# A change to a kernel

A Trainium2 kernel in Tile for eight cores. Each change is traced through the code before it is run; then its result is given, and at the end why.

## The inputs

From the reference program:

~~~python
D_MODEL = 2048
BATCH = 1
SEQ = 256
DEPTH = 2
N_MIXERS = 2
N_A_LAYERS = (DEPTH + 1) // 2
N_B_LAYERS = DEPTH // 2
DA_HEAD_DIM = 128
DA_HEADS = D_MODEL // (2 * DA_HEAD_DIM)
SW_HEAD_DIM = 64
SW_HEADS = D_MODEL // SW_HEAD_DIM
SW_KV_HEADS = SW_HEADS // 8
SW_GROUP = SW_HEADS // SW_KV_HEADS
SW_QKV_WIDTH = (SW_HEADS + 2 * SW_KV_HEADS) * SW_HEAD_DIM
WINDOW = 128
Q_BLOCK = 128
D_FF = 4 * D_MODEL
ROPE_THETA = 10000.0
LN_EPS = 1e-5
ALPHA = (2 * DEPTH) ** 0.25
BETA = (8 * DEPTH) ** -0.25
N_MOD = 6
kernel_name = "hybrid_diffattn_swa_sink_deepnorm_adaln"
_drawn_inputs = setup_float32
def setup_float32(seed: int = 0) -> dict:
    key = jax.random.key(0)
    ks = jax.random.split(key, 24)
    f32 = jnp.float32
    def nrm(k, shape, s):
        return jax.random.normal(k, shape, f32) * s
    D = D_MODEL
    return {
        "x": nrm(ks[0], (BATCH, SEQ, D), 1.0),
        "c": nrm(ks[1], (BATCH, D), 1.0),
        "w_ada": nrm(ks[2], (DEPTH, D, N_MOD * D), 0.2 * D ** -0.5),
        "b_ada": nrm(ks[3], (DEPTH, N_MOD * D), 0.02),
        "ln_mix_g": 1.0 + nrm(ks[4], (DEPTH, D), 0.02),
        "ln_mix_b": nrm(ks[5], (DEPTH, D), 0.02),
        "ln_mlp_g": 1.0 + nrm(ks[6], (DEPTH, D), 0.02),
        "ln_mlp_b": nrm(ks[7], (DEPTH, D), 0.02),
        "w_up": nrm(ks[8], (DEPTH, D, D_FF), D ** -0.5),
        "w_down": nrm(ks[9], (DEPTH, D_FF, D), BETA * D_FF ** -0.5),
        "a_w_qkv": nrm(ks[10], (N_A_LAYERS, D, 3 * D), D ** -0.5),
        "a_w_o": nrm(ks[11], (N_A_LAYERS, D, D), BETA * D ** -0.5),
        "a_lambda_q1": nrm(ks[12], (N_A_LAYERS, DA_HEAD_DIM), 0.1),
        "a_lambda_k1": nrm(ks[13], (N_A_LAYERS, DA_HEAD_DIM), 0.1),
        "a_lambda_q2": nrm(ks[14], (N_A_LAYERS, DA_HEAD_DIM), 0.1),
        "a_lambda_k2": nrm(ks[15], (N_A_LAYERS, DA_HEAD_DIM), 0.1),
        "a_subln_g": 1.0 + nrm(ks[16], (N_A_LAYERS, 2 * DA_HEAD_DIM), 0.02),
        "b_w_qkv": nrm(ks[17], (N_B_LAYERS, D, SW_QKV_WIDTH), D ** -0.5),
        "b_b_qkv": nrm(ks[18], (N_B_LAYERS, SW_QKV_WIDTH), 0.02),
        "b_sinks": nrm(ks[19], (N_B_LAYERS, SW_HEADS), 0.5),
        "b_w_o": nrm(ks[20], (N_B_LAYERS, D, D), BETA * D ** -0.5),
        "b_b_o": nrm(ks[21], (N_B_LAYERS, D), 0.02),
    }
def setup_float32(seed=0):
    import zlib
    import numpy as np
    out = dict(_drawn_inputs(seed))
    spreads = {}
    factors = {'a_lambda_q2': 3.091,
     'a_lambda_k2': 3.1,
     'a_subln_g': 22.42,
     'b_b_qkv': 7.227,
     'b_sinks': 8.0,
     'b_b_o': 3.819}
    for name, (base, spread) in spreads.items():
        noise = np.random.default_rng([zlib.crc32(name.encode()), seed]).standard_normal(out[name].shape)
        drawn = base * np.exp(spread * noise) if base else spread * noise
        out[name] = __import__('jax').numpy.asarray(drawn.astype(out[name].dtype))
    for name, factor in factors.items():
        out[name] = (out[name] * factor).astype(out[name].dtype)
    return out
def setup_inputs():
    return {k: jnp.asarray(v).astype(jnp.bfloat16) for k, v in setup_float32(0).items()}
~~~

## The kernel

This version passes the check below. Parts that the changes do not touch are left out, as marked.

~~~python
import math
import numpy as np
import ml_dtypes
from concourse import mybir, bass
F32 = mybir.dt.float32
BF = mybir.dt.bfloat16
ALU = mybir.AluOpType
ACT = mybir.ActivationFunctionType
AX = mybir.AxisListType.X
EPS = 1e-5
ALPHA = 4.0 ** 0.25
D = 2048
# ... lines 13 to 56 left out
def kernel(tc, ins, outs):
# ... lines 58 to 66 left out
    with (
        tc.sbuf_pool(name="w", bufs=13) as wp,
        tc.sbuf_pool(name="c", bufs=1) as cp,
        tc.sbuf_pool(name="t", bufs=2) as tp,
        tc.sbuf_pool(name="z", bufs=3) as zp,
        tc.sbuf_pool(name="res", bufs=3) as rp,
        tc.sbuf_pool(name="pay", bufs=1) as payp,
        tc.psum_pool(name="mm", bufs=4) as pm,
        tc.psum_pool(name="ax", bufs=2) as px,
        tc.psum_pool(name="sc", bufs=2) as psc,
        tc.manual_schedule(engines={mybir.EngineType.PE, mybir.EngineType.Pool, mybir.EngineType.DVE, mybir.EngineType.Activation, mybir.EngineType.SP}),
    ):
# ... lines 79 to 113 left out
        def throttled(i):
            if len(queue) >= WINDOW:
                tc.add_manual_dep(i.ins, queue[-WINDOW].ins.name, SYNC, reason="throttle")
            queue.append(i)
        W = {}
        def load(srcs, shape, key):
# ... lines 120 to 122 left out
            for a0 in range(4):
                for n, (s, c0, c1) in enumerate(srcs):
                    sl = slice(a0 * part, a0 * part + part)
# ... lines 126 to 147 left out
        def load_rest():
# ... lines 149 to 163 left out
                  (bqv[:, :, bass.ds((sp // 2) * 64 + 2304, 64)], 64, 128)], 256, ("kv1",))
            load([(bqv[:, :, bass.ds(sp * 256, 256)], 0, 256)], 256, ("q1",))
            load_ada(1, 2)
            load([(kview(ins["b_w_o"][0]), 0, 256)], 256, ("wo", 1))
            load_ada(1, 4)
            load_ada(1, 3)
            throttled(nc.sync.dma_start(out=csu[:], in_=table[:, NB:NB + 256]))
            load_mlp_up(1)
            load_ada(1, 5)
            load_mlp_down(1)
        ident = cst[:, 0:128]
        perm_a = cst[:, 128:256]
        wmask = cst[:, 256:512]
        causal = cst[:, 384:512]
        tCA, tSA = cst[:, 512:768], cst[:, 768:1024]
        perm_b = cst[:, 1024:1152]
        dup = cst[:, 1152:1280]
        duprot = cst[:, 1280:1408]
        tCB, tSB = cst[:, 1408:1664], cst[:, 1664:1920]
        warm = cp.tile([128, 4], F32, name="warm")
        nc.vector.memset(warm[:], 0.0)
        ones = cp.tile([128, 128], BF, name="ones")
        nc.vector.memset(ones[:], 1.0)
        onesd = cp.tile([128, 2], BF, name="onesd")
        nc.vector.memset(onesd[:], 1.0 / D)
        epst = cp.tile([128, 1], F32, name="epst")
        nc.vector.memset(epst[:], EPS)
        pc = px.tile([128, 1024], BF, name="pc", tag="ax")
        nc.tensor.transpose(pc[:, 0:16], crow[:], ident[0:16, 0:16])
        cact = cp.tile([128, 16], BF, name="cact")
        nc.scalar.activation(cact[:], pc[:, 0:16], ACT.Silu)
        nc.scalar.preload_act_table_set("natural_log_exp_and_others")
        xT = cp.tile([128, 2, 2, 128], BF, name="xT")
        p = pm.tile([128, 2, 2, 128], BF, name="ptx", tag="mm")
        for h in range(2):
            for j in range(2):
                nc.tensor.transpose(p[:, h, j, :], xo[:, h, j * 128:j * 128 + 128], ident)
        nc.vector.tensor_copy(xT[:], p[:])
        pt = px.tile([128, 1024], BF, name="pt", tag="ax")
        for j in range(2):
            nc.tensor.transpose(pt[:, 12 * j:12 * j + 12], rowa[:, 128 * j:128 * j + 128], ident[0:12, 0:12])
        cola = cp.tile([128, 2, 12], F32, name="cola")
        nc.vector.tensor_copy(cola[:].rearrange("p a b -> p (a b)"), pt[:, 0:24])
        def ada_b(l, s):
            return cola[:, :, 6 * l + s]
# ... lines 209 to 217 stand in the diff
            def finish():
                m = cp.tile([128, 2], F32, name=f"mod{l}{s}")
                if s in (1, 2, 4, 5):
                    nc.vector.scalar_tensor_tensor(m[:], p[:, 0:2], 1.0, ada_b(l, s), ALU.add, ALU.add)
                else:
                    nc.vector.tensor_tensor(m[:], p[:, 0:2], ada_b(l, s), ALU.add)
                mod[l, s] = m
            return finish
        HOLDS = [
            (("qkv0", 1, 0), ("h", 0, 1)),
            (("up", 0, 0, 0), ("o", 0, 0)),
            (("up", 0, 1, 0), ("o", 0, 1)),
            (("up", 0, 2, 0), ("u", 0, 0)),
            (("up", 0, 3, 0), ("u", 0, 1)),
            (("ada", 1, 0, 2), ("r", 0, 0)),
            (("kv1", 3), ("v", 0, 0)),
            (("ada", 1, 3, 0), ("o", 1, 0)),
            (("up", 1, 1, 0), ("u", 1, 0)),
        ]
        def dest(shape, name, dt=BF):
            return cp.tile(shape, dt, name=name)
        shared = {}
        distinct = []
        for h in range(2):
            bo = dest([128, 8, 256], f"bo{h}")
            wd = 264 if h == 0 else 260
            bu = dest([128, 8, wd], f"bu{h}")
            br = dest([128, 8, 64], f"br{h}")
            shared["h", 0, h] = bu[:, :, 0:256]
            shared["res", 1, h] = br[:]
            for l in range(2):
                shared["o", l, h] = shared["r", l, h] = bo[:]
                shared["f", 1, h, l] = bu[64 * l:64 * l + 64, :, 0:256]
                shared["r", 2, h, l] = bo[:, :, 128 * l:128 * l + 128]
                shared["u", l, h] = shared["v", l, h] = bu[:]
                shared["su", l, h] = shared["sv", l, h] = bu[:, :, wd - 4:wd]
            distinct += [bo, bu, br]
        xwarm = dest([128, 8, 4], "xwarm", F32)
        xgate = dest([128, 8, 2], "xgate", F32)
        shared["warm"], shared["gate"] = xwarm[:], xgate[:]
        distinct += [xwarm, xgate]
        with tc.collective(replica_groups=GROUPS, shared_outs=[t[:] for t in distinct], sems=NSEM) as cc:
            sems = list(cc.sems)
            def send(key, src, **kw):
                d = shared[key]
                s = sems.pop()
                cc.remote_dma_broadcast_einops(d, src, remote_sem=s, **kw)
# ... lines 265 to 272 left out
            for h in range(2):
                pay = payp.tile([128, 264], BF, name="payh", tag=f"pay{h}")
                for j in range(2):
                    ev["h", 0, h] = nc.vector.tensor_scalar(pay[:, 128 * j:128 * j + 128], xT[:, h, j, :], mod[0, 1][:, j:j + 1], mod[0, 0][:, j:j + 1], ALU.mult, ALU.add)
                send(("h", 0, h), pay[:, 0:256], **AG)
            load_rest()
            small_loads_c()
            def columns(rows, n, name):
                pt = px.tile([128, 1024], BF, name="pt" + name, tag="ax")
                for j in range(2):
                    nc.tensor.transpose(pt[:, n * j:n * j + n], rows[:, 128 * j:128 * j + 128], ident[0:n, 0:n])
# ... lines 284 to 293 left out
            nc.vector.tensor_tensor(lpf[:], colb[:, 0, 0:2], colb[:, 1, 0:2], ALU.mult)
            pl = px.tile([128, 512], F32, name="pl", tag="ax")
# ... lines 296 to 301 left out
            nc.vector.tensor_scalar(gsub[:], colb[:, :, 2], 1.0 - lam_init, None, ALU.mult)
            res = {}
            qk, vtok, q1, v1, z, st, hid, ab_up = {}, {}, {}, {}, {}, {}, {}, {}
# ... lines 305 to 307 left out
            def qkv0(h):
                d = shared["h", 0, h]
                for m in range(2):
                    qs = tp.tile([128, 2, 128], BF, name="qs", tag="qs", bufs=4)
                    p = pm.tile([128, 2, 128], F32, name="pqk", tag="mm")
# ... lines 313 to 315 left out
                    nc.scalar.activation(qs[:], p[:], ACT.Copy, scale=scale_a if m == 0 else 1.0)
                    rot0[h, m] = qs
                    yield
                pv = pm.tile([128, 512], F32, name="pv", tag="mm")
# ... lines 320 to 322 left out
                nc.scalar.copy(vt[:], pv[:, 0:256])
                vtok[h] = vt
                yield
            def rope0(h, m):
                hs = slice(h * 128, h * 128 + 128)
                qs = rot0[h, m]
                pr = pm.tile([128, 2, 128], F32, name="prot", tag="mm")
                nc.tensor.matmul(pr[:], perm_a, qs[:], start=True, stop=True)
                t1 = tp.tile([128, 2, 128], BF, name="t1", tag=f"t1{m}")
                t2 = tp.tile([128, 2, 128], BF, name="t2", tag=f"t2{m}")
                nc.vector.tensor_tensor(t1[:], qs[:], tCA[:, hs].unsqueeze(1).to_broadcast([128, 2, 128]), ALU.mult)
                nc.vector.tensor_tensor(t2[:], pr[:], tSA[:, hs].unsqueeze(1).to_broadcast([128, 2, 128]), ALU.mult)
                if m == 0:
                    qk[h] = (t1, t2)
                else:
                    nc.vector.tensor_tensor(k0[:, :, hs], t1[:], t2[:], ALU.add)
            def attn0(h):
                nk = h + 1
                ks = slice(0, 128 * nk)
                s = psc.tile([128, 2, 256], F32, name="s", tag="s")
                for c in range(2):
                    for n in range(2):
                        nc.tensor.matmul(s[:, c, ks], qk[h][n][:, c, :], k0[:, c, ks], start=(n == 0), stop=False)
                    nc.tensor.matmul(s[:, c, h * 128:h * 128 + 128], ident, causal, start=False, stop=True)
                mx = tp.tile([128, 2], F32, name="mx")
                nc.vector.tensor_reduce(mx[:], s[:, 0:2, ks], AX, ALU.max, negate=True)
                e = tp.tile([128, 2, 256], BF, name="e", tag="e")
                sm = tp.tile([128, 2], F32, name="sm")
                for c in range(2):
                    nc.scalar.activation(e[:, c, ks], s[:, c, ks], ACT.Exp, bias=mx[:, c:c + 1], accum_out=sm[:, c:c + 1])
                yield
                rc = tp.tile([128, 3], F32, name="rc")
                nc.vector.reciprocal(rc[:, 0:2], sm[:])
                nc.vector.tensor_scalar(rc[:, 2:3], rc[:, 1:2], nlam[:], None, ALU.mult)
                a = tp.tile([128, 256], BF, name="a")
                nc.vector.tensor_scalar(a[:, ks], e[:, 0, ks], rc[:, 0:1], None, ALU.mult)
                nc.vector.scalar_tensor_tensor(a[:, ks], e[:, 1, ks], rc[:, 2:3], a[:, ks], ALU.mult, ALU.add)
                pt_ = px.tile([128, 1024], BF, name="pat", tag="ax")
                for b in range(nk):
                    nc.tensor.transpose(pt_[:, b * 128:b * 128 + 128], a[:, b * 128:b * 128 + 128], ident)
                aT = tp.tile([128, 256], BF, name="aT")
                nc.vector.tensor_copy(aT[:, ks], pt_[:, ks])
                yield
                po = pm.tile([128, 512], F32, name="po", tag="mm")
                for b in range(nk):
                    nc.tensor.matmul(po[:, 0:256], aT[:, b * 128:b * 128 + 128], vtok[b][:], start=(b == 0), stop=(b == nk - 1))
                sq = tp.tile([128, 256], BF, name="sq")
                rs = tp.tile([128, 1], F32, name="rs")
                nc.scalar.activation(sq[:], po[:, 0:256], ACT.Square, scale=1.0 / 16.0, accum_out=rs[:])
                nc.scalar.activation(rs[:], rs[:], ACT.Ln, bias=epst[:])
                nc.scalar.activation(rs[:], rs[:], ACT.Exp, scale=-0.5)
                on = tp.tile([128, 256], BF, name="on")
                nc.scalar.activation(on[:], po[:, 0:256], ACT.Copy, scale=rs[:])
                yield
                pt_ = px.tile([128, 1024], BF, name="pot", tag="ax")
                o = tp.tile([128, 2, 128], BF, name="o")
                for j in range(2):
                    nc.tensor.transpose(pt_[:, j * 128:j * 128 + 128], on[:, j * 128:j * 128 + 128], ident)
                for j in range(2):
                    ev["o", 0, h] = nc.vector.tensor_scalar(o[:, j, :], pt_[:, j * 128:j * 128 + 128], gsub[:, j:j + 1], None, ALU.mult)
                send(("o", 0, h), o[:].rearrange("p a b -> p (a b)"), **AG)
                yield
            spare = []
            def heat(n):
                if not spare:
# ... lines 388 to 407 stand in the diff
                d = shared["v", 0, h][:, :, 0:2 * wd].rearrange("p r (j t) -> p r j t", j=2)
                q1[h] = [None, None]
                def project(n):
                    p = pm.tile([128, 130], F32, name="pq1", tag="mm")
                    w = W["q1",] if n < 2 else W["kv1",]
                    c0 = 128 * n if n < 2 else 0
                    for k in range(16):
                        nc.tensor.matmul(p[:, 0:wd], w[:, k, c0:c0 + 128], d[:, k // 2, k % 2, 0:wd], start=(k == 0), stop=(k == 15))
                    return p
                def centre(n, p):
                    if h == 0:
                        nc.vector.tensor_tensor(ab_q[:, n, :], p[:, 128:130], abq_bias[:, n, :], ALU.add)
                    t = tp.tile([128, 128], F32, name=f"tq{n}", tag=("tup", "rup", "tq")[n])
                    nc.vector.scalar_tensor_tensor(t[:], st["v", 0, h][:, 0:128], ab_q[:, n, 0:1], p[:, 0:128], ALU.mult, ALU.subtract)
                    return t
                def normalize(n, t):
                    nc.vector.tensor_tensor(t[:], t[:], st["v", 0, h][:, 128:256], ALU.mult)
                    qs = tp.tile([128, 128], BF, name=f"qs1{n}")
                    nc.scalar.activation(qs[:], t[:], ACT.Identity, bias=ab_q[:, n, 1:2], scale=-1.0)
                    return qs
                def rope_q(n, qs):
                    pr = px.tile([128, 128], F32, name="prq", tag="ax")
                    nc.tensor.matmul(pr[:], perm_b, qs[:], start=True, stop=True)
                    t1 = tp.tile([128, 128], BF, name="t11", tag=f"t1{n}")
                    t2 = tp.tile([128, 128], BF, name="t21", tag=f"t2{n}")
                    nc.vector.tensor_tensor(t1[:], qs[:], tCB[:, hs], ALU.mult)
                    nc.vector.tensor_tensor(t2[:], pr[:], tSB[:, hs], ALU.mult)
                    q1[h][n] = (t1, t2)
                def rope_k(kv):
# ... lines 437 to 449 stand in the diff
                    kv = normalize(2, centre(2, p2))
                    yield
                    add_k(*rope_k(kv))
                    yield
                    p0 = project(0)
                    yield
                    p1 = project(1)
                    yield
                    qs0 = normalize(0, centre(0, p0))
                    rope_q(0, qs0)
                    yield
                else:
                    p0 = project(0)
                    yield
                    tk, t0 = centre(2, p2), centre(0, p0)
                    kv = normalize(2, tk)
                    qs0 = normalize(0, t0)
                    yield
                    tt = rope_k(kv)
                    rope_q(0, qs0)
                    add_k(*tt)
                    yield
                    p1 = project(1)
                    yield
                qs1 = normalize(1, centre(1, p1))
                yield
                rope_q(1, qs1)
# ... lines 477 to 490 stand in the diff
                    sm = tp.tile([128, 2], F32, name=f"sm{m}")
# ... lines 492 to 499 stand in the diff
                    nc.vector.tensor_tensor(es[:], nm[:], sinkf[:, c], ALU.add)
# ... lines 501 to 512 stand in the diff
                    nc.vector.tensor_scalar(e[:, 0, ks], e[:, 0, ks], sm[:, 0:1], None, ALU.mult)
                    if m == 0 or h == 1:
# ... lines 515 to 532 stand in the diff
                        po = psc.tile([128, 2, 256], F32, name="s", tag="s")[:, 0, 0:128]
                    else:
# ... lines 535 to 541 stand in the diff
            def small(shape, name):
                return cp.tile(shape, F32, name=name)
            aff = {}
            def affine(kind, l, g, b, gate, ml, s_sc, s_sh):
                ab = cp.tile([128, 2, 2], BF, name=f"ab{kind}{l}")
# ... lines 547 to 557 stand in the diff
                    nc.vector.tensor_tensor(ab[:, :, 1], t[:], mod[ml, s_sh][:], ALU.add)
# ... lines 559 to 574 stand in the diff
                zt = zp.tile([128, 2, 128], BF, name="z")
                zz = tp.tile([128, 2, 128], BF, name="zz")
                for j in range(2):
# ... lines 578 to 584 stand in the diff
                    nc.vector.tensor_copy(pay[:, :, 128:130], ab[:])
                ps = px.tile([128, 512], F32, name="pst", tag="ax")
                for q, src in ((0, zt), (1, zz)):
                    for j in range(2):
                        nc.tensor.matmul(ps[:, q:q + 1], src[:, j, :], onesd[:, 0:1], start=(j == 0), stop=(j == 1))
                hi = whole[:, 2 * wd:2 * wd + 2]
                nc.vector.tensor_copy(hi, ps[:, 0:2])
                ev[kind, l, h] = nc.vector.tensor_tensor(whole[:, 2 * wd + 2:2 * wd + 4], ps[:, 0:2], hi, ALU.subtract)
                send((kind, l, h), whole, **AG)
                yield
            def rstd_of(mean, name):
                nv = tp.tile([128, 1], F32, name="nv" + name)
                nc.vector.tensor_scalar(nv[:], mean[:, 0:1], mean[:, 0:1], mean[:, 1:2], ALU.mult, ALU.subtract)
                rs = tp.tile([128, 1], F32, name="rs" + name)
                nc.scalar.activation(rs[:], nv[:], ACT.Ln, bias=epst[:], scale=-1.0)
                nc.scalar.activation(rs[:], rs[:], ACT.Exp, scale=-0.5)
                return rs
            def stats(kind, l, h):
                d = shared["s" + kind, l, h]
                ss = tp.tile([128, 2], F32, name="ss")
                nc.vector.tensor_reduce(ss[:], d.rearrange("p r (a f) -> p f r a", a=2), mybir.AxisListType.XY, ALU.add)
                rs = rstd_of(ss, "t")
                dg = tp.tile([128, 3, 128], BF, name="dg")
                nc.vector.tensor_scalar(dg[:, 0, :], ident, ss[:, 0:1], None, ALU.mult)
                yield
                nc.vector.tensor_scalar(dg[:, 1, :], ident, rs[:], None, ALU.mult)
                nc.vector.scalar_tensor_tensor(dg[:, 2, :], ident, rs[:], dg[:, 1, :], ALU.mult, ALU.subtract)
                yield
                ps = px.tile([128, 512], F32, name="pst2", tag="ax")
                nc.tensor.matmul(ps[:, 0:256], ones[:], dg[:, 0:2, :], start=True, stop=False)
                nc.tensor.matmul(ps[:, 128:256], ones[:], dg[:, 2, :], start=False, stop=True)
                t = zp.tile([128, 256], F32, name="st")
                nc.scalar.copy(t[:], ps[:, 0:256])
                st[kind, l, h] = t
                yield
            def residual(kind, l, h, nkey, ga, ba):
                s_ = st[kind, l, h]
                t = tp.tile([128, 2, 128], F32, name="rt", tag="rt")
                r = rp.tile([128, 2, 128], F32, name="res", tag="res")
                nc.vector.tensor_tensor(t[:], z[kind, l, h][:], s_[:, 0:128].unsqueeze(1).to_broadcast([128, 2, 128]), ALU.subtract)
                nc.vector.tensor_tensor(t[:], t[:], s_[:, 128:256].unsqueeze(1).to_broadcast([128, 2, 128]), ALU.mult)
# ... lines 626 to 632 stand in the diff
                    nc.vector.tensor_scalar(r[:], src, m, None, ALU.mult)
                else:
                    nc.vector.scalar_tensor_tensor(r[:], src, m, add, ALU.mult, ALU.add)
                return r
            def wo(l, h):
                d = shared["o", l, h].rearrange("p r (j t) -> p r j t", j=2)
                p = pm.tile([128, 2, 256], F32, name="pwo", tag="mm")
                for j in range(2):
                    for k in range(16):
                        nc.tensor.matmul(p[:, j, 0:128], W["wo", l][:, k, j * 128:j * 128 + 128], d[:, k // 2, k % 2, :], start=(k == 0), stop=(k == 15))
                    yield
                yield from push("u", l, h, p)
            def up(l, h, lag=1, flush=(), split=(), halves=()):
                wd = 130 if h == 0 else 128
                d = shared["u", l, h][:, :, 0:2 * wd].rearrange("p r (j t) -> p r j t", j=2)
                if h == 0:
                    hid[l] = cp.tile([128, 8, 256], BF, name="hid")
                    ab_up[l] = small([128, 8, 2], f"abup{l}")
                s_, done = None, 0
                def finish(n, t):
                    nc.vector.tensor_tensor(t[:], t[:], s_[:, 128:256], ALU.mult)
                    r = tp.tile([128, 128], F32, name="rup")
                    nc.scalar.activation(r[:], t[:], ACT.Relu, bias=ab_up[l][:, n, 1:2], scale=-1.0)
                    nc.scalar.activation(hid[l][:, n, h * 128:h * 128 + 128], r[:], ACT.Square)
                ps, ts = {}, {}
                def evac(n):
                    if h == 0:
                        nc.vector.tensor_copy(ab_up[l][:, n, :], ps[n][:, 128:130])
                    if n:
                        finish(n - 1, ts[n - 1])
                    ts[n] = tp.tile([128, 128], F32, name="tup")
                    nc.vector.scalar_tensor_tensor(ts[n][:], s_[:, 0:128], ab_up[l][:, n, 0:1], ps[n][:, 0:128], ALU.mult, ALU.subtract)
                    if n == 7:
                        finish(7, ts[7])
                for n in range(8):
                    w = W["up", l, n // 2]
                    c0 = (n % 2) * 128
                    ps[n] = p = pm.tile([128, 512], F32, name="pup", tag="mm")
                    for k in range(16):
                        nc.tensor.matmul(p[:, 0:wd], w[:, k, c0:c0 + 128], d[:, k // 2, k % 2, 0:wd], start=(k == 0), stop=(k == 15))
                        if k == 7 and n in halves:
                            yield
                    if n in split:
                        yield
                    if n >= lag:
                        s_ = st["u", l, h]
# ... lines 679 to 683 left out
            def down0(h):
                src = cp.tile([128, 8, 256], BF, name=f"dsrc{h}")
                for g in range(4):
                    w = W["dn", 0, g]
                    for f in range(4):
                        if f % 2 == 0:
                            p = pm.tile([128, 2, 128], F32, name="pdn", tag="mm")
                        for k in range(8):
                            nc.tensor.matmul(p[:, f % 2, :], w[:, k, f * 128:f * 128 + 128], hid[0][:, k, h * 128:h * 128 + 128], start=(k == 0), stop=(k == 7))
                        if f % 2:
                            dst = src[:, 2 * g + f // 2, :]
# ... lines 695 to 697 left out
                            else:
                                nc.scalar.copy(dst, s_)
                            if (g, f) == (3, 3):
                                send(("r", 0, h), src[:], **A2A)
                            yield
            def fold0(h):
                d = shared["r", 0, h]
                p = pm.tile([128, 2, 128], F32, name="pfold", tag="mm")
# ... lines 706 to 709 left out
            def resend(h):
                r = res["t", 1, h]
                src = cp.tile([128, 8, 2, 2, 16], BF, name=f"rsrc{h}")
                for j in range(2):
                    v = r[:, j, :].rearrange("p (s t) -> p s t", s=8)
                    nc.vector.tensor_copy(src[:, :, 0, j, :], v)
                    nc.vector.tensor_tensor(src[:, :, 1, j, :], v, src[:, :, 0, j, :], ALU.subtract)
                send(("res", 1, h), src[:].rearrange("p s a j t -> p s (a j t)"), **A2A)
            def down1(h):
# ... lines 719 to 724 left out
                def evac(q):
# ... lines 726 to 729 left out
                    if q % 2:
                        ev["last"] = nc.vector.tensor_scalar(dst, s_, gt, None, ALU.mult)
                    else:
                        nc.scalar.activation(dst, s_, ACT.Copy, scale=gt)
                    if c == 7:
                        send(("r", 2, h, half), whole[:, half].rearrange("p s t c -> p s (t c)"), **A2A)
                for q in range(16):
# ... lines 737 to 740 left out
                    ps[q] = p = pm.tile([128, 128], F32, name="pdl", tag="mm")[:]
# ... lines 742 to 749 left out
            def rows1():
                pr = pm.tile([128, 512], F32, name="prow", tag="mm")
                nc.tensor.matmul(pr[:], sel8, row8[:].rearrange("p a b -> p (a b)"), start=True, stop=True)
                nc.scalar.copy(grow[:].rearrange("p a b -> p (a b)"), pr[:])
                nc.vector.tensor_copy(grpf[:], csu[:, 0:128])
            sel8 = csu[0:8, 128:256]
            grpf = small([128, 128], "grpf")
            def tail(h):
                dr = shared["res", 1, h].rearrange("p c (a j t) -> p a j t c", a=2, j=2)
                rst = tp.tile([128, 2, 2, 128], BF, name="rst")
# ... lines 760 to 762 left out
                for j in range(2):
# ... lines 764 to 769 left out
                    sp_ = tp.tile([128, 2], F32, name=f"sfp{j}")
                    junk = tp.tile([128, 128], BF, name="junk")
                    nc.scalar.activation(junk[:], p, ACT.Square, accum_out=sp_[:, 1:2])
                    nc.vector.tensor_reduce(sp_[:, 0:1], p, AX, ALU.add)
                    ps.append(p)
                    sums.append(sp_)
                    yield
                pg = px.tile([128, 512], F32, name="pg", tag="ax")
                for j in range(2):
                    nc.tensor.matmul(pg[:, 0:2], grpf[:], sums[j][:], start=(j == 0), stop=(j == 1))
                mean = tp.tile([128, 2], F32, name="meanf")
                nc.vector.tensor_copy(mean[:], pg[:, 0:2])
                t = [tp.tile([128, 128], F32, name=f"tf{j}") for j in range(2)]
                def scale(j):
                    nc.vector.scalar_tensor_tensor(t[j][:], ps[j], mean[:, 0:1], grow[:, 0, 128 * j:128 * j + 128], ALU.subtract, ALU.mult)
                rs = rstd_of(mean, "f")
                scale(0)
                scale(1)
                fo = tp.tile([128, 256], BF, name="fo")
                for j in range(2):
                    nc.vector.scalar_tensor_tensor(fo[:, 128 * j:128 * j + 128], t[j][:], rs[:], grow[:, 1, 128 * j:128 * j + 128], ALU.mult, ALU.add)
# ... lines 791 to 798 left out
            def go(g, n=99):
                for _ in range(n):
                    if next(g, g) is g:
                        break
            qa, qb, aa, ab_ = qkv0(0), qkv0(1), attn0(0), attn0(1)
            go(qa, 1)
            go(qb, 1)
# ... lines 806 to 808 left out
            go(qb, 1)
            go(qa)
            go(aa, 1)
            rope0(1, 0)
            go(qb)
            go(aa, 1)
            rope0(1, 1)
            go(aa, 1)
            go(ab_, 1)
            go(aa)
            ada(0, 2)
            go(ab_, 1)
            go(ab_, 1)
            for h in range(2):
                res["u", 0, h] = rp.tile([128, 2, 128], F32, name="res", tag="res")
                nc.vector.tensor_scalar(res["u", 0, h][:], xT[:, h], ALPHA, None, ALU.mult)
            ada(0, 4)
            go(ab_)
            ada(0, 3)
            affine("u", 0, mix_g[0], mix_b[0], mod[0, 2], 0, 4, 3)
            wa, wb = wo(0, 0), wo(0, 1)
            go(wa, 3)
            go(wa)
            go(wb)
            colc = columns(rowc, 6, "c")
            mlp_g, mlp_b = [[colc[:, :, 2 * n + l] for l in range(2)] for n in range(2)]
            abq_bias = cp.tile([128, 3, 2], F32, name="abqb")
            nc.vector.memset(abq_bias[:], 0.0)
            nc.vector.tensor_copy(abq_bias[:, 0:2, 1], colc[:, :, 4])
            nc.vector.tensor_copy(abq_bias[:, 2:3, 1], colc[:, 0:1, 5])
            nsink = cp.tile([128, 4], F32, name="nsink")
            nc.vector.tensor_scalar(nsink[:], sink[:], -1.0, None, ALU.mult)
            sinkf = cp.tile([128, 4], F32, name="sinkf")
            nc.vector.tensor_copy(sinkf[:], sink[:])
            ga0 = scaled("a", mix_g[0], ALPHA)
            ba0 = scaled("b", mix_b[0], ALPHA)
            ua, ub = up(0, 0), up(0, 1)
            sa, sb = stats("u", 0, 0), stats("u", 0, 1)
            go(ua, 1)
            go(sa)
            go(ua, 5)
            go(sb, 2)
            go(ua)
            go(ub, 1)
            go(sb)
            go(ub, 2)
# ... lines 855 to 861 stand in the diff
            go(da)
            ada(0, 5)
            go(db, 2)
            ada(1, 1)
            shift0 = affine("v", 0, mlp_g[0], mlp_b[0], mod[0, 5], 1, 1, 0)
            fa, fb = fold0(0), fold0(1)
            go(fa, 2)
            ada(1, 0)
            shift0()
            go(fa)
            go(db, 1)
            residual("u", 0, 1, ("v", 0), ga0, ba0)
            go(db, 2)
            qa, qb = qkv1(0), qkv1(1)
            aa, ab_ = attn1(0), attn1(1)
            sa, sb = stats("v", 0, 0), stats("v", 0, 1)
            go(sa, 2)
            go(qa, 1)
            go(db, 1)
            go(sa)
            go(qa, 1)
            go(db)
            go(qa, 1)
            go(qa, 2)
            heat(2)
            go(qa, 1)
            go(qa, 1)
            go(aa, 1)
            go(fb, 1)
            go(qa, 1)
# ... lines 892 to 907 stand in the diff
            go(qb, 1)
            go(sb)
            mod14 = ada_mm(1, 4)
            ga1 = scaled("a1", mlp_g[0], ALPHA)
# ... lines 912 to 919 stand in the diff
            go(qb, 1)
            go(wa, 1)
            go(ab_, 1)
# ... lines 923 to 928 stand in the diff
            go(wa)
            go(qb, 1)
# ... lines 931 to 951 stand in the diff
            go(ua, 1)
            residual("u", 1, 0, ("t", 1), ga2, ba2)
            resend(0)
            go(ua)
# ... lines 956 to 966 stand in the diff
            ta, tb = tail(0), tail(1)
            go(da, 2)
            go(db, 1)
            go(da, 2)
            go(db, 1)
            go(da, 2)
            go(db, 1)
            go(ta, 1)
            go(da)
            go(tb, 1)
            go(db, 3)
            go(ta, 1)
            go(db, 1)
            go(ta, 1)
            go(db, 1)
            go(ta, 1)
            go(tb, 1)
            spare.clear()
            heat(3)
            go(ta)
            go(tb)
            for unit, event in HOLDS:
                tc.add_manual_dep(units[unit].ins, ev[event].ins.name, SYNC, reason="hold")
~~~

## The check

Each version is built for the chip and then run in the instruction-level simulator with its race detector on. The run must end, and the outputs must be finite and agree with the reference within bounds. A version can fail by a data race, a semaphore race, a deadlock, NaN or inf, wrong values, a read of memory that it has not written, or a refusal by the build. The simulator fills memory that was never written with NaN and refuses most reads of bytes that still belong to an earlier tile. Tile gives a tile its slot at its first write; tiles of one tag take their slots in the order in which the code first writes them, while other ready work may be reordered; a deadlock over slots is found when the kernel is built.

## Change 1, to the kernel above

~~~diff
--- before.py
+++ after.py
@@ -209,9 +209,9 @@
         mod = {}
         def ada(l, s):
             ada_mm(l, s)()
-        def ada_mm(l, s):
+        def ada_mm(l, s, pool=None):
             w = W["ada", l, s]
-            p = px.tile([128, 512], F32, name="pada", tag="ax")
+            p = pool.tile([128, 512], F32, name="pada", tag="mm") if pool else px.tile([128, 512], F32, name="pada", tag="ax")
             for j in range(2):
                 for k in range(16):
                     nc.tensor.matmul(p[:, j:j + 1], w[:, k, 128 * j:128 * j + 128], cact[:, k:k + 1], start=(k == 0), stop=(k == 15))
@@ -388,20 +388,13 @@
                     spare.append(psc.tile([128, 2, 256], F32, name="s", tag="s"))
                 for _ in range(n):
                     nc.tensor.matmul(spare[0][:].rearrange("p a b -> p (a b)"), ident, cst[:, 512:1024], start=True, stop=True)
-            k1 = cp.tile([128, 2, 256], BF, name="k1")
-            ck = cp.tile([128, 2, 256], BF, name="ck")
-            sk = cp.tile([128, 2, 256], BF, name="sk")
+            k1 = cp.tile([128, 256], BF, name="k1")
+            ck = cp.tile([128, 256], BF, name="ck")
+            sk = cp.tile([128, 256], BF, name="sk")
             ab_q = cp.tile([128, 3, 2], F32, name="abq")
-            def zeros1():
-                for h in range(2):
-                    v1[h] = cp.tile([128, 2, 128], BF, name=f"vd{h}")
-                    nc.gpsimd.memset(v1[h][:], 0.0)
-                for t in (ck, sk):
-                    nc.gpsimd.memset(t[:], 0.0)
             def tables1():
                 for t, src in ((ck, tCB), (sk, tSB)):
-                    nc.vector.tensor_scalar(t[0:64, 0, :], src[0:64], 8.0, None, ALU.mult)
-                    nc.vector.tensor_scalar(t[64:128, 1, :], src[64:128], 8.0, None, ALU.mult)
+                    nc.vector.tensor_scalar(t[:], src, 8.0, None, ALU.mult)
             def qkv1(h):
                 hs = slice(h * 128, h * 128 + 128)
                 wd = 130 if h == 0 else 128
@@ -437,13 +430,13 @@
                     pr = px.tile([128, 2, 128], F32, name="prk", tag="ax")
                     nc.tensor.matmul(pr[:, 0, :], dup, kv[:], start=True, stop=True)
                     nc.tensor.matmul(pr[:, 1, :], duprot, kv[:], start=True, stop=True)
-                    t3 = tp.tile([128, 2, 128], BF, name="t31")
-                    t4 = tp.tile([128, 2, 128], BF, name="t41")
-                    nc.vector.tensor_tensor(t3[:], pr[:, 0:1, :].to_broadcast([128, 2, 128]), ck[:, :, hs], ALU.mult)
-                    nc.vector.tensor_tensor(t4[:], pr[:, 1:2, :].to_broadcast([128, 2, 128]), sk[:, :, hs], ALU.mult)
+                    t3 = tp.tile([128, 128], BF, name="t31")
+                    t4 = tp.tile([128, 128], BF, name="t41")
+                    nc.vector.tensor_tensor(t3[:], pr[:, 0, :], ck[:, hs], ALU.mult)
+                    nc.vector.tensor_tensor(t4[:], pr[:, 1, :], sk[:, hs], ALU.mult)
                     return t3, t4
                 def add_k(t3, t4):
-                    nc.vector.tensor_tensor(k1[:, :, hs], t3[:], t4[:], ALU.add)
+                    nc.vector.tensor_tensor(k1[:, hs], t3[:], t4[:], ALU.add)
                 p2 = project(2)
                 yield
                 if h == 0:
@@ -477,14 +470,14 @@
                 pvt = px.tile([128, 1024], BF, name="pvt", tag="ax")
                 nc.tensor.transpose(pvt[:, 0:128], kv[:], ident)
                 yield
-                for n in range(2):
-                    nc.scalar.copy(v1[h][:, n, 64 * n:64 * n + 64], pvt[:, 64:128])
+                v1[h] = cp.tile([128, 64], BF, name=f"vd{h}")
+                nc.scalar.copy(v1[h][:], pvt[:, 64:128])
                 yield
             def attn1(h):
                 nk = h + 1
                 ks = slice(0, 128 * nk)
-                pairs = []
-                for m in range(2):
+                pairs, pTs = {}, {}
+                def scores(m):
                     s = spare.pop() if spare else psc.tile([128, 2, 256], F32, name="s", tag="s")
                     nm = tp.tile([128, 2], F32, name=f"nm{m}")
                     e = tp.tile([128, 2, 256], BF, name=f"e1{m}", tag=f"e{m}")
@@ -492,8 +485,9 @@
                     es = tp.tile([128, 2], F32, name=f"es{m}")
                     c = slice(2 * m, 2 * m + 2)
                     for n in range(2):
+                        rows = slice(64 * n, 64 * n + 64)
                         for i in range(2):
-                            nc.tensor.matmul(s[:, n, ks], q1[h][m][i][:], k1[:, n, ks], start=(i == 0), stop=False)
+                            nc.tensor.matmul(s[:, n, ks], q1[h][m][i][rows], k1[rows, ks], start=(i == 0), stop=False)
                         nc.tensor.matmul(s[:, n, ks], ident, wmask if h else causal, start=False, stop=True)
                     nc.vector.tensor_reduce(nm[:], s[:, :, ks], AX, ALU.max, negate=True)
                     nc.vector.tensor_tensor(nm[:], nm[:], nsink[:, c], ALU.min)
@@ -501,12 +495,8 @@
                     for n in range(2):
                         nc.scalar.activation(e[:, n, ks], s[:, n, ks], ACT.Exp, bias=nm[:, n:n + 1], accum_out=sm[:, n:n + 1])
                     nc.scalar.activation(es[:], es[:], ACT.Exp)
-                    pairs.append((e, sm, es))
-                    if m == 0:
-                        yield
-                yield
-                pTs = []
-                for m in range(2):
+                    pairs[m] = (e, sm, es)
+                def scaled_probs(m):
                     e, sm, es = pairs[m]
                     nc.vector.tensor_tensor(sm[:], sm[:], es[:], ALU.add)
                     nc.vector.reciprocal(sm[:], sm[:])
@@ -515,18 +505,34 @@
                         nc.vector.tensor_scalar(e[:, 1, ks], e[:, 1, ks], sm[:, 1:2], None, ALU.mult)
                     else:
                         nc.scalar.activation(e[:, 1, ks], e[:, 1, ks], ACT.Copy, scale=sm[:, 1:2])
-                for m in range(2):
+                def transposed(m):
                     e, sm, es = pairs[m]
                     pt_ = px.tile([128, 2, 2, 128], BF, name="pat1", tag="ax")
                     for n in range(2):
                         for b in range(nk):
                             nc.tensor.transpose(pt_[:, b, n, :], e[:, n, b * 128:b * 128 + 128], ident)
-                    pT = tp.tile([128, 2, 2, 128], BF, name=f"pT{m}")
-                    nc.scalar.copy(pT[:, 0:nk], pt_[:, 0:nk])
-                    pTs.append(pT)
-                    if m == 0:
-                        yield
-                yield
+                    pTs[m] = tp.tile([128, 2, 2, 128], BF, name=f"pT{m}")
+                    nc.scalar.copy(pTs[m][:, 0:nk], pt_[:, 0:nk])
+                scores(0)
+                yield
+                if h == 0:
+                    scores(1)
+                    yield
+                    scaled_probs(0)
+                    scaled_probs(1)
+                    transposed(0)
+                    yield
+                    transposed(1)
+                    yield
+                else:
+                    scaled_probs(0)
+                    transposed(0)
+                    yield
+                    scores(1)
+                    yield
+                    scaled_probs(1)
+                    transposed(1)
+                    yield
                 o = tp.tile([128, 2, 128], BF, name="o")
                 for m in range(2):
                     if h:
@@ -535,7 +541,7 @@
                         po = pm.tile([128, 128], F32, name="po1", tag="mm")[:]
                     for n in range(2):
                         for b in range(nk):
-                            nc.tensor.matmul(po, v1[b][:, n, :], pTs[m][:, b, n, :], start=(n == 0 and b == 0), stop=(n == 1 and b == nk - 1))
+                            nc.tensor.matmul(po[64 * n:64 * n + 64], v1[b][:], pTs[m][:, b, n, :], start=(b == 0), stop=(b == nk - 1))
                     ev["o", 1, h] = nc.scalar.copy(o[:, m, :], po)
                 send(("o", 1, h), o[:].rearrange("p a b -> p (a b)"), **AG)
                 yield
@@ -547,11 +553,7 @@
                 nc.vector.tensor_tensor(ab[:, :, 0], g, mod[ml, s_sc][:], ALU.mult)
                 af = small([128, 2], f"af{kind}{l}")
                 nc.vector.tensor_copy(af[:], ab[:, :, 0])
-                ag = small([128, 2], f"ag{kind}{l}")
-                nc.vector.tensor_tensor(ag[:], af[:], gate, ALU.mult)
-                aff[kind, l] = (ab, af, ag, gate)
-                for h in range(2):
-                    ares(kind, l, h)
+                aff[kind, l] = (ab, af, gate)
                 def shift():
                     t = small([128, 2], f"abt{kind}{l}")
                     nc.vector.tensor_tensor(t[:], b, mod[ml, s_sc][:], ALU.mult)
@@ -559,16 +561,8 @@
                 if (ml, s_sh) in mod:
                     shift()
                 return shift
-            ar = {}
-            def ares(kind, l, h):
-                if (kind, l) not in aff or (kind, l, h) not in res or (kind, l, h) in ar:
-                    return
-                t = zp.tile([128, 2, 128], F32, name="ares")
-                for j in range(2):
-                    nc.scalar.activation(t[:, j, :], res[kind, l, h][:, j, :], ACT.Copy, scale=aff[kind, l][1][:, j:j + 1])
-                ar[kind, l, h] = t
             def push(kind, l, h, y):
-                ab, af, ag, gate = aff[kind, l]
+                ab, af, gate = aff[kind, l]
                 wd = 130 if h == 0 else 128
                 whole = payp.tile([128, 264], BF, name="pay", tag=f"pay{h}")[:, 0:2 * wd + 4]
                 pay = whole[:, 0:2 * wd].rearrange("p (a b) -> p a b", a=2)
@@ -578,7 +572,7 @@
                     nc.vector.scalar_tensor_tensor(zt[:, j, :], y[:, j, 0:128], gate[:, j:j + 1], res[kind, l, h][:, j, :], ALU.mult, ALU.add)
                 nc.scalar.activation(zz[:], zt[:], ACT.Square)
                 for j in range(2):
-                    nc.vector.scalar_tensor_tensor(pay[:, j, 0:128], y[:, j, 0:128], ag[:, j:j + 1], ar[kind, l, h][:, j, :], ALU.mult, ALU.add)
+                    nc.scalar.activation(pay[:, j, 0:128], zt[:, j, :], ACT.Copy, scale=af[:, j:j + 1])
                 z[kind, l, h] = zt
                 yield
                 if h == 0:
@@ -626,7 +620,6 @@
                 for j in range(2):
                     nc.scalar.activation(r[:, j, :], t[:, j, :], ACT.Identity, bias=ba[:, j:j + 1], scale=ga[:, j:j + 1])
                 res[nkey + (h,)] = r
-                ares(*nkey, h)
             def scaled(tag, src, m, add=None):
                 r = small([128, 2], f"scl{tag}")
                 if add is None:
@@ -855,7 +848,6 @@
             residual("u", 0, 0, ("v", 0), ga0, ba0)
             go(ub, 3)
             da, db = down0(0), down0(1)
-            zeros1()
             go(da, 4)
             go(ub)
             tables1()
@@ -892,16 +884,16 @@
             go(fb, 1)
             go(aa, 1)
             go(fb)
-            heat(3)
-            mod12 = ada_mm(1, 2)
+            mod12 = ada_mm(1, 2, pm)
+            heat(4)
             go(qa)
-            heat(2)
             go(aa, 1)
             heat(1)
+            go(aa, 1)
             mod12()
             go(aa)
             wa, wb = wo(1, 0), wo(1, 1)
-            heat(4)
+            heat(1)
             go(qb, 1)
             go(sb, 1)
             go(sb, 1)
@@ -912,8 +904,8 @@
             gb = small([128, 2], "gbo")
             nc.vector.tensor_tensor(gb[:], mod[1, 2][:], bo_col, ALU.mult)
             ba1 = scaled("b1", mlp_b[0], ALPHA, gb[:])
+            go(qb, 1)
             residual("v", 0, 0, ("u", 1), ga1, ba1)
-            go(qb, 1)
             mod14()
             shift1 = affine("u", 1, mix_g[1], mix_b[1], mod[1, 2], 1, 4, 3)
             go(wa, 1)
@@ -923,6 +915,7 @@
             go(wa, 1)
             go(qb, 1)
             go(qb, 1)
+            go(ab_, 1)
             mod13 = ada_mm(1, 3)
             mod13()
             shift1()
@@ -931,21 +924,19 @@
             go(ab_, 1)
             go(qb)
             rows1()
+            heat(3)
+            go(ab_, 1)
             ua, ub = up(1, 0), up(1, 1)
             sa, sb = stats("u", 1, 0), stats("u", 1, 1)
-            heat(3)
-            go(ab_, 1)
-            heat(1)
-            go(ab_, 1)
-            go(ab_)
             go(sa, 2)
             go(ua, 1)
+            go(ab_)
             go(sa)
             go(ua, 1)
             residual("v", 0, 1, ("u", 1), ga1, ba1)
             ga2 = scaled("a2", mix_g[1], ALPHA)
             ba2 = scaled("b2", mix_b[1], ALPHA)
-            go(ua, 2)
+            go(ua, 3)
             go(wb, 3)
             go(ua, 1)
             go(wb)
@@ -956,11 +947,12 @@
             go(sb, 2)
             go(ub, 1)
             go(sb)
-            go(ub, 4)
+            go(ub, 3)
             mod15 = ada_mm(1, 5)
-            go(ub)
+            go(ub, 2)
             mod15()
             send("gate", mod[1, 5][:], **AG)
+            go(ub)
             residual("u", 1, 1, ("t", 1), ga2, ba2)
             resend(1)
             da, db = down1(0), down1(1)
~~~

### Trace

1. The diff, in order.
- `ada_mm` gains `pool`. With `pm` the `pada` tile takes tag `mm` (4 banks) instead of `ax` (2 banks).
- `k1`, `ck`, `sk` shrink from [128,2,256] to [128,256]. `zeros1` and its Pool memsets go, and `tables1` writes whole tiles.
- `rope_k`/`add_k` lose the pair axis.
- `v1[h]` becomes [128,64], made at its copy.
- `attn1` is split into helpers. Score matmuls use 64-row operands, and its yields change order for h=1.
- `po` is written in two 64-partition halves.
- `ag`, `ares` and `ar` go; `push` forms `pay` from `zt` on ScalarE.
- The driver moves `heat`, `mod12`, `mod15`, `residual` and several `go` calls.

2. Are the K values the same? Formerly `ck[0:64,0]` and `ck[64:128,1]` held 8 times the table and the rest was zero, so `k1[:, n]` was live only in rows 64n to 64n+63. Now `nc.vector.tensor_scalar(t[:], src, 8.0, ...)` fills all 128 rows and `k1[:, hs]` holds both halves stacked. The score reads `q1[h][m][i][rows], k1[rows, ks]` with rows 0:64 for n=0 and 64:128 for n=1. The dropped rows contributed products with zero, so the sums are equal. Every byte of `ck`, `sk` and `k1` that is read is written first; h=0 reads only columns 0:128.

3. Are the 64-row operands legal, and do two row tiles collide? Both operands start at partition 0 or at 64, which the Trainium skill's TensorE page lists as tile starts. The PSUM page warns that different row tiles must not write one bank at the same time, and `s` is 2*256*4 = 2048 bytes, one bank. The PE order for one `m` is: rows 0-63 twice, the full 128-row `ident` mask matmul into `s[:, 0, ks]`, rows 64-127 twice, another full mask matmul. The full matmul shares row groups with both neighbours, and matmuls start and end in program order, so it separates the two row tiles. The next `scores(1)` writes another `s` tile. The suspicion closes on the `ident` line inside the `n` loop.

4. Accumulation bits in `s`: n=0 runs start, add, mask add. The n=1 start clears the whole bank's bits but not its data, and n=0 needs no further add by then. `tensor_reduce` reads `s[:, :, ks]`, both halves written.

5. `po[64 * n:64 * n + 64]`: lhsT `v1[b]` is [128,64], so M=64, with column tiles at 0 and 64. For h=1: n=0 b=0 starts, b=1 adds; n=1 b=0 starts in quadrants 2-3, b=1 adds. The zero region is the bank times the written quadrants, so the halves are independent. `o[:, m, :]` then reads 128 written partitions. Heads land where the old 64n columns of `v1` put them.

6. Is `v1` written before use? `go(qa)` ends the copy of h=0 before the final `go(aa)`. `go(qb)` comes before `rows1()`, hence before the final `go(ab_)`. Its source `pvt[:, 64:128]` lies inside the transposed 128 columns. Both `v1[0]` and `v1[1]` therefore exist in time.

7. Yields of `attn1(0)`: scores 0; scores 1; scale both and transpose 0; transpose 1; output. Driver: the first `go(aa,1)` follows `rope_q(0)`. The second follows the `go(qa,1)` that runs `rope_q(1)`. The third and fourth sit either side of `heat(1)`, then `mod12()`, then the output. For h=1: `scores(0)` comes after the step with `rope_k`, `rope_q(0)` and `add_k`; scale and transpose 0 after two more `go(qb,1)`; `scores(1)` after `rope_q(1)`; transpose 1; output. All `q1`, `k1`, `pairs` and `pTs` entries exist when read.

8. Slots of tag `s` (2): A is heated, popped for h=0 `scores(0)` and read by its exponentials. B serves `scores(1)`. C is made by `heat(4)` after both have their readers issued, heated twice more, and popped by h=1 `scores(0)`. D serves h=1 `scores(1)`; E is heated three times and not touched again before `spare.clear()`. The two `po` tiles follow with D and E finished. No first write comes before a release it needs.

9. Slots of `ax` (2) and `mm` (4). `mod12` now holds an `mm` bank until `mod12()`, and only `qa`'s copy, transposes and heat lie between. In `ax`, `pvt` is live across `go(fb)`, whose `pst` makes two. `mod14` is live over one `go(qb,1)` (centre and normalize, no `ax`) and a residual. `mod15` is live over `go(ub, 2)`, which uses `mm`. In `mm`, `pwo` coexists with at most a projection or the `pup` tiles; the `up` yield tail is left out, but its printed `evac` consumes each tile, and nothing printed exceeds four.

10. Does `push` still give the right value? Old: y*(af*gate) + res*af. New: (y*gate + res)*af from bf16 `zt`. These agree algebraically, with one more bf16 rounding, and the statistics are already taken from `zt`. A [128,1] fp32 `scale` on ScalarE is legal, and `zt` is written in the loop above. The printed lines leave no `ag` or `ar` reader.

11. Pool `z`, `st`, `res` (3 each): `z` for ("u",1,0) is the fifth, and `residual("v",0,0)` precedes it. `st` for ("u",1,0) comes with only ("v",0,1) surely live. `residual("v",0,0)` now follows `go(qb,1)` but still precedes the `go(wa,1)` that runs `push`, which reads its `res`.

12. Shared buffers: can a peer's ("u",1,0) overwrite `bu0` while it is read as ("v",0,0)? A peer needs this core's ("o",1,0), which follows all three projections and the statistics through `scores` and `po`. The same holds for h=1. `bo` is rewritten by ("o",1,h) only after every fold that fed ("v",0,h). The HOLDS keys `ev["o", 1, h]` and `ev[kind, l, h]` are still assigned, and the load held on ("o",1,0) feeds `mod13`, which comes later.

13. `mod15()` and its gate send move ahead of the final `go(ub)`; `W["ada",1,5]` is loaded before the down weights, and each core pops semaphores in the same order. `mod[1,5]` is written before the send.

14. Weighing: no step yields a fault. The riskiest new access is the pair of row tiles into one `s` bank, closed by the full-height `ident` matmul between them. The forecast is that the version passes, with residual doubt over the left-out `up` tail and slot timing.

Verdict before the run: it passes the check (chance of passing: 87 in 100).

### Result

The version failed with a data race.

~~~text
concourse.bass_interp.WorkerRaceCondition: Worker process crashed during simulation: 1 (exit code 1), 2 (exit code 1), 3 (exit code 1), 4 (exit code 1), 5 (exit code 1), 6 (exit code 1), 7 (exit code 1), 8 (exit code 1)
Worker 1 raised bass_rust.PsumBankConflict: PSUM bank conflict (core 0): PE WRITE(s_1943) and the earlier PE WRITE(s_1943) both use PSUM bank 6, partitions 0-31, and nothing orders them: the earlier instruction is PE instruction #2221 and engine PE is only synchronized with PE instructions through #2217. PSUM collision: two Tensor Engine matmuls from different row tiles (stationary operands at SBUF partitions 0 and 64, tiling mode 64x128) write the same PSUM bank quadrant (partitions 0-127 and 0-127) without ordering. The PE array runs different row tiles of one tiling mode concurrently; on tr [cut]
Prior Instruction I-1969 :  PE Matmult out=[dt.float32@s_1943_set:[[512, 128], [1, 128]]] in=[dt.bfloat16@k1_479_set:[[256, 64], [1, 128]], dt.bfloat16@t21_1955_set:[[128, 64], [1, 128]]] start_tensor_calc=False stop_tensor_calc=False tile_size=(64, 128) tile_position=(0, 0) ldweights=False  layer=timed_kernel
Current Instruction I-1971 :  PE Matmult out=[dt.float32@s_1943_set+256:[[512, 128], [1, 128]]] in=[dt.bfloat16@k1_479_set+16384:[[256, 64], [1, 128]], dt.bfloat16@t11_1954_set+8192:[[128, 64], [1, 128]]] start_tensor_calc=True stop_tensor_calc=False tile_size=(64, 128) tile_position=(64, 0) ldweights=False  layer=timed_kernel
Prior Instruction Traceback:
File "kernel.py", line 881, in kernel
go(aa, 1)
File "kernel.py", line 794, in go
if next(g, g) is g:
File "kernel.py", line 516, in attn1
scores(0)
File "kernel.py", line 490, in scores
nc.tensor.matmul(s[:, n, ks], q1[h][m][i][ro
~~~

## Trying a fix

The message, complete where needed, names two TensorE writes to `s_1943` in bank 6. The prior one, I-1969 (#2221), is `scores(0)` with n=0, i=1: `t21`, 64 rows at partition 0. The current one, I-1971, is n=1, i=0: `t11`, 64 rows at 64, 256 columns further. PE is synchronized only through #2217. The `ident` matmul between them supplies queue order, not a completion wait, so step 3's closing does not hold. The change's `[rows]` operands made the two row tiles, and one `s` tile holds both; `scores(1)` repeats the slip. The Trainium skill's PSUM page lets different row tiles share no bank at once. Giving each row tile its own bank is one cure: tile n with column block m does this with two `s` slots and keeps the stacked `k1`.

~~~diff
--- before.py
+++ after.py
@@ -477,7 +477,9 @@
                 nk = h + 1
                 ks = slice(0, 128 * nk)
-                pairs, pTs = {}, {}
+                pairs, pTs, banks = {}, {}, []
                 def scores(m):
-                    s = spare.pop() if spare else psc.tile([128, 2, 256], F32, name="s", tag="s")
+                    if m == 0:
+                        banks.append(spare.pop() if spare else psc.tile([128, 2, 256], F32, name="s", tag="s"))
+                        banks.append(psc.tile([128, 2, 256], F32, name="s", tag="s"))
                     nm = tp.tile([128, 2], F32, name=f"nm{m}")
                     e = tp.tile([128, 2, 256], BF, name=f"e1{m}", tag=f"e{m}")
@@ -488,11 +490,12 @@
                         rows = slice(64 * n, 64 * n + 64)
                         for i in range(2):
-                            nc.tensor.matmul(s[:, n, ks], q1[h][m][i][rows], k1[rows, ks], start=(i == 0), stop=False)
-                        nc.tensor.matmul(s[:, n, ks], ident, wmask if h else causal, start=False, stop=True)
-                    nc.vector.tensor_reduce(nm[:], s[:, :, ks], AX, ALU.max, negate=True)
+                            nc.tensor.matmul(banks[n][:, m, ks], q1[h][m][i][rows], k1[rows, ks], start=(i == 0), stop=False)
+                        nc.tensor.matmul(banks[n][:, m, ks], ident, wmask if h else causal, start=False, stop=True)
+                    for n in range(2):
+                        nc.vector.tensor_reduce(nm[:, n:n + 1], banks[n][:, m, ks], AX, ALU.max, negate=True)
                     nc.vector.tensor_tensor(nm[:], nm[:], nsink[:, c], ALU.min)
                     nc.vector.tensor_tensor(es[:], nm[:], sinkf[:, c], ALU.add)
                     for n in range(2):
-                        nc.scalar.activation(e[:, n, ks], s[:, n, ks], ACT.Exp, bias=nm[:, n:n + 1], accum_out=sm[:, n:n + 1])
+                        nc.scalar.activation(e[:, n, ks], banks[n][:, m, ks], ACT.Exp, bias=nm[:, n:n + 1], accum_out=sm[:, n:n + 1])
                     nc.scalar.activation(es[:], es[:], ACT.Exp)
                     pairs[m] = (e, sm, es)
~~~

Between slot changes each bank now takes one 64-row tile beside full-height matmuls. A start for m=1 clears bits after m=0 has finished and leaves its data. Two `s` slots suffice: `heat(4)` and `heat(3)` each follow `scores(1)`, which issues the last readers. The new risks are that both slots stay held across both `scores` calls and that Tile must order bank sharing between engines. A left-out `heat`, or a second fault hidden by this one, remains possible; a pass is likely. Chance of passing: 84 in 100.

The patched version passed the check.

The run confirms that one bank per row tile clears the conflict, with slots that suffice; the patched version was not run on a chip. The patch cures the fault and keeps the stacked `k1`. It gives up an overlap: `scores(1)` writes both banks that `scores(0)` filled, so its matmuls wait for those readers. One `tensor_reduce` becomes two. No other printed place needs mending.

## Why change 1 failed

The PSUM page of the Trainium skill decides the case: different row tiles must not write one bank at the same time, and software has to keep them apart. Before the change the zero halves of `k1[:, n]` let every score matmul read all 128 rows, so there was no pair of row tiles and queue order was enough.

For the chip it is unclear. The page reports real collisions between row tiles, and the TensorE page says that matmuls start and end in program order. Whether a full-height matmul between the two keeps them apart on a chip was not tried.

The trace in hindsight. Step 3 went wrong. It found the place and the warning, then closed with "program order, so it separates the two row tiles". It took queue order past a full-height matmul for synchronization.

The rules pointed the other way: Tile gives two TensorE instructions queue order only, which is not enough across row tiles. The code showed no wait on another engine between the two writes.

Step 4's accumulation argument is not at fault: it needs only that PSUM writes land in issue order, which the PSUM page states. The patched version keeps the start flags, with the column block now chosen by `m`. Step 14 named this pair as the riskiest access but repeated the closure. Step 5's column halves of `po` stay in the patched version, which passed. Step 8's slot count changes with the patch: the two `s` slots of one `h` are both held until `scores(1)` has been read.

To carry over. When a change cuts a matmul's contraction into row tiles, here at partitions 0 and 64, check that no two different row tiles of one tiling mode write one PSUM bank and quadrant without a wait for completion or an explicit drain between the writes. A bank for each row tile removes the need for that wait. A full-height matmul between them on the same queue does not count as ordering for this check.
